# A change to a kernel

A Trainium2 kernel in Tile. Each change is traced through the code before it is run; then its result is given, and at the end why.

## The inputs

From the reference program:

~~~python
D_MODEL = 1024
BATCH = 1
SEQ = 512
DEPTH = 1
CHUNK = 64
PLE_DIM = 256
EPS = 1e-6
D_SGU = 1024
SGU_BLOCK = 128
SGU_HEADS = 8
SGU_HEAD_DIM = D_SGU // SGU_HEADS
D_CONV = 1024
CONV_WIDTH = 31
D_POOL = 1024
POOL_WINDOWS = (2, 4, 8, 16)
POOL_GROUPS = len(POOL_WINDOWS)
POOL_GROUP_DIM = D_POOL // POOL_GROUPS
N_BRANCH = 3
D_IN = 2 * D_SGU + 2 * D_CONV + D_POOL + N_BRANCH * D_MODEL
SPLITS = (2 * D_SGU, 2 * D_SGU + 2 * D_CONV, 2 * D_SGU + 2 * D_CONV + D_POOL)
D_FF = -(-8 * D_MODEL // (3 * 256)) * 256
GDN_HEADS = 4
GDN_DK = 128
GDN_DV = 128
GDN_CONV = 4
ATT_HEADS = 8
ATT_DH = 64
ATT_BAND = 9
REL_CLIP = 128
D_FF_2 = 2816
FFN_CONV = 3
KEY_A = GDN_HEADS * GDN_DK
VAL_A = GDN_HEADS * GDN_DV
WIDTH_B = ATT_HEADS * ATT_DH
IN_SIZES = (KEY_A, KEY_A, VAL_A, VAL_A, GDN_HEADS, GDN_HEADS,
            WIDTH_B, WIDTH_B, WIDTH_B, D_MODEL, D_MODEL)
IN_SPLITS = tuple(sum(IN_SIZES[:i + 1]) for i in range(len(IN_SIZES) - 1))
D_IN_2 = sum(IN_SIZES)
def setup_inputs(seed=0):
    out = dict(first_inputs(seed))
    for name, value in second_inputs(seed + 1).items():
        if name != "x":
            out[name + "_2"] = value
    return out
def setup_inputs(seed=0):
    import zlib
    import numpy as np
    out = dict(_drawn_inputs(seed))
    spreads = {}
    factors = {'g_sgu_v': 3.12,
     'b_sgu_v': 8.0,
     'b_dw': 3.539,
     'b_conv_ln': 7.383,
     'norm_mix_w_2': 8.0,
     'gdn_norm_w_2': 8.0,
     'rel_bias_2': 3.293,
     'norm_ffn_w_2': 17.074,
     'conv_ffn_b_2': 18.206,
     'norm_final_w_2': 7.466}
    for name, (base, spread) in spreads.items():
        noise = np.random.default_rng([zlib.crc32(name.encode()), seed]).standard_normal(out[name].shape)
        drawn = base * np.exp(spread * noise) if base else spread * noise
        out[name] = __import__('jax').numpy.asarray(drawn.astype(out[name].dtype))
    for name, factor in factors.items():
        out[name] = (out[name] * factor).astype(out[name].dtype)
    return out
~~~

## The kernel

This version passes the check below. Parts that the changes do not touch are left out, as marked.

~~~python
from collections import deque
from contextlib import ExitStack
import concourse.bass as bass
import concourse.tile as tile
from concourse import mybir
F32 = mybir.dt.float32
F32R = mybir.dt.float32r
I32 = mybir.dt.int32
AF = mybir.ActivationFunctionType
ALU = mybir.AluOpType
AX = mybir.AxisListType
P = 128
T = 512
D = 1024
NB = 8
NT = 4
DFF = 2816
NF = DFF // P
EPS = 1e-6
TAPS = 31
NEG = -1e30
DH_SCALE = 64 ** -0.5
DK_SCALE = 128 ** -0.5
VEC = {}
# ... lines 25 to 34 left out
NVEC = _col
def build(tc, d, out):
# ... lines 37 to 41 left out
    const = root.enter_context(tc.tile_pool(name="const", bufs=1))
    wp = root.enter_context(tc.tile_pool(name="wp", bufs=1))
    acts = root.enter_context(tc.tile_pool(name="acts", bufs=1))
    small = root.enter_context(tc.tile_pool(name="small", bufs=1))
    dram = root.enter_context(tc.tile_pool(name="dram", bufs=1, space=bass.MemoryType.DRAM))
    S = {}
    ALL = slice(0, T)
    HALVES = (slice(0, T // 2), slice(T // 2, T))
    vec = const.tile([P, NVEC], F32, name="vec")
    gin = const.tile([P, NB], F32, name="gin")
    ident = const.tile([P, P], F32, name="ident")
    ones = const.tile([P, P], F32, name="ones")
    def v(name, i=0):
        o, _ = VEC[name]
        return vec[:, o + i:o + i + 1]
    def blk(pool, tag, bufs, dt=F32, shape=(P, T)):
        return pool.tile(list(shape), dt, tag=tag, bufs=bufs, name=tag)
    def tmp():
        return blk(small, "t", 4)
    def sgt():
        return blk(small, "sg", 3)
    PS = {}
    def open_psum(name, banks):
        if PS:
            PS["stack"].close()
        PS["stack"] = ExitStack()
        PS["pool"] = PS["stack"].enter_context(
            tc.tile_pool(name=name, bufs=1, space=bass.MemoryType.PSUM, reuse_waits="tile"))
        PS["banks"] = banks
        PS["aux"] = "aux"
    def auxps(tag=None):
        tag = tag or PS["aux"]
        return PS["pool"].tile([P, T], F32, tag=tag, bufs=PS["banks"][tag], name=tag)
    def mmps():
        return auxps("mm")
    def acopy(o, i, scale=1.0):
        act.activation(out=o, in_=i, func=AF.Copy, scale=scale)
    def tt(o, a, b, op):
        dve.tensor_tensor(out=o, in0=a, in1=b, op=op)
    def ts(o, a, s1, s2, op0, op1=None):
        if op1 is None:
            dve.tensor_scalar(out=o, in0=a, scalar1=s1, scalar2=None, op0=op0)
        else:
            dve.tensor_scalar(out=o, in0=a, scalar1=s1, scalar2=s2, op0=op0, op1=op1)
    def stt(o, a, s, b, op0, op1):
        dve.scalar_tensor_tensor(out=o, in0=a, scalar=s, in1=b, op0=op0, op1=op1)
    def split(src, hi, lo):
        acopy(hi, src)
        tt(lo, src, hi.bitcast(F32), ALU.subtract)
    def split_scaled(src, g, hi, lo):
        acopy(hi, src, g)
        stt(lo, src, g, hi.bitcast(F32), ALU.mult, ALU.subtract)
    def pair(set_):
        if set_ == "A":
            return blk(acts, "xh", 8, F32R), blk(acts, "xl", 8, F32R)
        return blk(acts, "th", 8, F32R), blk(acts, "tl", 8, F32R)
    class Parts:
        def __init__(self, tiles):
            self.tiles = tiles
        def __getitem__(self, key):
            c = key[1]
            i = c.start // T
            return self.tiles[i][:, c.start - i * T:c.stop - i * T]
    def prep(src, hold=None):
        n = src.shape[-1]
        raw = wp.tile([P, D], F32, tag="raw", bufs=2, name="raw")
        nc.sync.dma_start(raw[:, :n], src)
        if hold is not None:
            hi, lo = [], []
            for c0 in range(0, n, T):
                h, l = hold(), hold()
                split(raw[:, c0:c0 + T], h, l)
                hi.append(h)
                lo.append(l)
            return Parts(hi), Parts(lo)
        hi = wp.tile([P, D], F32R, tag="whi", bufs=4, name="whi")
        lo = wp.tile([P, D], F32R, tag="wlo", bufs=4, name="wlo")
        split(raw[:, :n], hi[:, :n], lo[:, :n])
        return hi, lo
    def mm3(ps, wh, wl, xh, xl, first, last):
        pe.matmul(ps, wh, xh, start=first, stop=False)
        pe.matmul(ps, wh, xl, start=False, stop=False)
        pe.matmul(ps, wl, xh, start=False, stop=last)
    def bcast_mid(ap2, n):
        return ap2.unsqueeze(1).to_broadcast([ap2.shape[0], n, ap2.shape[1]])
    def bcast_last(ap2, n):
        return ap2.unsqueeze(2).to_broadcast([ap2.shape[0], ap2.shape[1], n])
    def v3(ap2):
        return ap2.rearrange("p (b t) -> p b t", t=P)
    def rsqrt_small(m, shape, out=None):
        it = small.tile(shape, I32, tag="rs_i", bufs=2, name="rs_i")
        y = small.tile(shape, F32, tag="rs_y", bufs=2, name="rs_y")
        t = small.tile(shape, F32, tag="rs_t", bufs=2, name="rs_t")
        ts(it, m.bitcast(I32), 1, None, ALU.logical_shift_right)
        ts(y.bitcast(I32), it, -1, 0x5F3759DF, ALU.mult, ALU.add)
        for i in range(3):
            tt(t, m, y, ALU.mult)
            stt(t, t, -0.5, y, ALU.mult, ALU.mult)
            o = y if out is None or i < 2 else out
            stt(o, t, 1.5, y, ALU.add, ALU.mult)
            y = o
        return y
    def rstd_tm(sqs, scale, c=ALL, out=None):
        b0, b1 = c.start // P, c.stop // P
        ps = auxps()
        for b in range(b0, b1):
            for i, s in enumerate(sqs):
                pe.matmul(ps[:, b - b0:b - b0 + 1], s[:, b * P:(b + 1) * P], ones[:, 0:1],
                          start=(i == 0), stop=(i == len(sqs) - 1))
        m = small.tile([P, b1 - b0], F32, tag="rs_m", bufs=2, name="rs_m")
        ts(m, ps[:, :b1 - b0], scale, EPS, ALU.mult, ALU.add)
        return rsqrt_small(m, [P, b1 - b0], out)
    def rowcast(y):
        nb = y.shape[1]
        dg = blk(*S["dg"])
        tt(v3(dg)[:, :nb], bcast_mid(ident, nb), bcast_last(y, P), ALU.mult)
        r = auxps()
        pe.matmul(r[:, :nb * P], ones, dg[:, :nb * P], start=True, stop=True)
        return r[:, :nb * P]
    class SqSum:
        def __init__(self):
            self.acc = None
        def add(self, src, c=ALL):
            sq = blk(small, "sq", 3)
            act.activation(out=sq[:, c], in_=src, func=AF.Square)
            if self.acc is None:
                assert c == ALL
                self.acc = sq
            else:
                tt(self.acc[:, c], self.acc[:, c], sq[:, c], ALU.add)
        def parts(self):
            return [self.acc]
    steps = []
    bgq = deque()
    def step(fn, chunk=None, bg=2400, hold=None):
        steps.append((chunk, fn, bg, hold))
    def emit():
        chunks = [(c, hold) for c, _, _, hold in steps if c is not None]
        pos = 0
        used = 0
        ready = deque()
        LA = 2
        for c, fn, bg, _ in steps:
            if c is not None:
                used += 1
                while pos < len(chunks) and pos < used + min(LA, used - 1):
                    ready.append(prep(*chunks[pos]))
                    pos += 1
                fn(*ready.popleft())
            else:
                fn()
            import builtins
            if not hasattr(builtins,'STEPMAP'): builtins.STEPMAP=[]
            q=[nm for nm in ('n','name','hf','k0','j') if nm in (fn.__code__.co_freevars)]
            builtins.STEPMAP.append((nc.cur_bb.bb.instructions[-1].name, fn.__qualname__.split('.')[-3]+':'+fn.__code__.co_name+str(fn.__defaults__)[:40], str(c)[:60] if c is not None else ''))
            while bg > 0 and bgq:
                cost, f = bgq.popleft()
                f()
                bg -= cost
        assert not bgq
    def flush_bg():
        while bgq:
            bgq.popleft()[1]()
    def kchunks(kb):
        kmax = 8 if kb <= 8 else -(-kb // (-(-kb // 8)))
        return [(k0, min(kb, k0 + kmax)) for k0 in range(0, kb, kmax)]
    def linear(name, nbs, kb, xs, consume, bg=2400, tag="mm"):
        for n in nbs:
            st = {}
            for k0, k1 in kchunks(kb):
                def fn(wh, wl, n=n, k0=k0, k1=k1, st=st):
                    if k0 == 0:
                        st["ps"] = auxps(tag)
                    for k in range(k0, k1):
                        xh, xl = xs(k)
                        w = slice((k - k0) * P, (k - k0 + 1) * P)
                        mm3(st["ps"], wh[:, w], wl[:, w], xh, xl, k == 0, k == kb - 1)
                    if k1 == kb:
                        consume(n, st["ps"], ALL)
                step(fn, d[name][n][:, k0 * P:k1 * P], bg)
    def linear_halves(name, nbs, kb, xs, consume, then=None, hold=None):
        held = {}
        for hf, c in enumerate(HALVES):
            for n in nbs:
                for k0, k1 in kchunks(kb):
                    def body(n=n, k0=k0, k1=k1, c=c):
                        if k0 == 0:
                            held[n, "ps"] = mmps()
                        ps = held[n, "ps"][:, :T // 2]
                        wh, wl = held[n, k0]
                        for k in range(k0, k1):
                            xh, xl = xs(k)
                            w = slice((k - k0) * P, (k - k0 + 1) * P)
                            mm3(ps, wh[:, w], wl[:, w], xh[:, c], xl[:, c], k == 0, k == kb - 1)
                        if k1 == kb:
                            consume(n, ps, c)
                    if hf == 0:
                        def fn(wh, wl, n=n, k0=k0, body=body):
                            held[n, k0] = (wh, wl)
                            body()
                        step(fn, d[name][n][:, k0 * P:k1 * P], hold=hold)
                    else:
                        step(body)
            if then is not None:
                step(lambda c=c: then(c))
    def linear_tm(name, halves, kb, xs, consume, tag2, between=None):
        for hf in halves:
            st = {}
            cuts = [0, 1] if between is not None and hf == 0 else [0]
            cuts += list(range(2, kb + 1, 2))
            for k0, k1 in zip(cuts, cuts[1:]):
                def fn(wh, wl, hf=hf, k0=k0, k1=k1, st=st):
                    if k0 == 0:
                        st["ps"] = [mmps(), mmps(), auxps(tag2), auxps(tag2)]
                    for k in range(k0, k1):
                        xh, xl = xs(k)
                        c = slice((k - k0) * T, (k - k0 + 1) * T)
                        for tb in range(NT):
                            t = slice(tb * P, (tb + 1) * P)
                            ps = st["ps"][tb]
                            pe.matmul(ps, xh[:, t], wh[:, c], start=(k == 0), stop=False)
                            pe.matmul(ps, xh[:, t], wl[:, c], start=False, stop=False)
                            pe.matmul(ps, xl[:, t], wh[:, c], start=False, stop=(k == kb - 1))
                    if k1 == kb:
                        for tb in range(NT):
                            consume(hf, tb, st["ps"][tb])
                step(fn, d[name][hf][:, k0 * T:k1 * T])
                if between is not None and (hf, k1) == (0, 6):
                    step(between)
    def xa(k):
        return S["A"][k]
    def xb(k):
        return S["B"][k]
    def to_dram(name, src):
        t = dram.tile([P, T], F32, tag=name, name=name)
        nc.sync.dma_start(t, src)
        return t
    hp = ExitStack()
    st1 = ExitStack()
    st2 = ExitStack()
    def begin():
        open_psum("ps1", {"mm": 5, "aux": 3})
        p1 = S["p1"] = st1.enter_context(tc.tile_pool(name="p1", bufs=1, reuse_waits="tile"))
        nc.sync.dma_start(gin, d["gin"])
        dve.memset(ones, 1.0)
        act.activation(out=small.tile([P, 1], F32, name="warm"), in_=ones[:, :1], func=AF.Gelu_apprx_tanh)
        S["h"] = []
        for n in range(NB):
            t = blk(p1, "vm", 8)
            (nc.scalar if n else nc.sync).dma_start(t, d["xT"][n])
            S["h"].append(t)
        S["A"], S["B"] = [], []
        S["dg"] = (p1, "dg", 1)
    def x_first(k):
        if k == len(S["B"]):
            hi, lo = pair("B")
            split_scaled(S["h"][k], gin[:, k:k + 1], hi, lo)
            S["B"].append((hi, lo))
        return S["B"][k]
    step(begin)
    def begin2():
        p1 = S["p1"]
        nc.scalar.dma_start(ident, d["ident"])
        ss = SqSum()
        for n in range(NB):
            ss.add(S["h"][n])
        S["Rtm"] = small.tile([P, NT], F32, tag="Rtm", bufs=2, name="Rtm")
        dve.tensor_copy(S["Rtm"], rstd_tm(ss.parts(), 1.0 / D))
        r = rowcast(S["Rtm"])
        for n in range(NB):
            t = tmp()
            stt(t, S["h"][n], gin[:, n:n + 1], r, ALU.mult, ALU.mult)
            hi, lo = pair("A")
            split(t, hi, lo)
            S["A"].append((hi, lo))
        nc.scalar.dma_start(vec, d["vec"])
        S["wsT"] = p1.tile([P, 8, P], F32, name="wsT")
        S["bs"] = p1.tile([P, 8, P], F32, name="bs")
        for nm in ("gv", "bv"):
            S[nm] = [blk(p1, "cv", 8) for _ in range(2)]
            for hf in range(2):
                nc.scalar.dma_start(S[nm][hf], d[nm][:, hf * T:(hf + 1) * T])
        nc.scalar.dma_start(S["wsT"], d["wsT"])
        nc.scalar.dma_start(S["bs"], d["bs"])
        nc.gpsimd.memset(S["wsT"][64:P, :, 0:64], 0.0)
        S["cv"] = [None] * NB
        S["v"] = [[None, None] for _ in range(NT)]
    def sgu_v(hf, tb, ps):
        t = blk(S["p1"], "vm", 8)
        act.activation(out=t, in_=ps, func=AF.Gelu_apprx_tanh, scale=S["Rtm"][:, tb:tb + 1])
        S["v"][tb][hf] = t
    linear_tm("w_sv", range(2), 8, x_first, sgu_v, "aux", begin2)
    def sgu_ln():
        mv = small.tile([P, NT, 2], F32, tag="mv", bufs=1, name="mv")
        for tb in range(NT):
            st = small.tile([P, 2, dve.BN_STATS_DIM], F32, tag="bst", bufs=2, name="bst")
# ... lines 338 to 340 left out
        m = small.tile([P, NT], F32, tag="rs_m", bufs=2, name="rs_m")
        ts(m, mv[:, :, 1], EPS, None, ALU.add)
        y = rsqrt_small(m, [P, NT])
        for hf in range(2):
            for tb in range(NT):
                t = S["v"][tb][hf]
                ts(t, t, mv[:, tb, 0:1], y[:, tb:tb + 1], ALU.subtract, ALU.mult)
                tt(t, t, S["gv"][hf], ALU.mult)
                tt(t, t, S["bv"][hf], ALU.add)
        S["B"] = [None] * NB
    step(sgu_ln)
    def conv_gate(n, ps, c):
        S["csig"] = sgt()
        act.activation(out=S["csig"], in_=ps, func=AF.Sigmoid)
    def conv_a(n, ps, c):
        h = blk(S["p1"], "hc", 2)
        tt(h, ps, S["csig"], ALU.mult)
        acc = S["cv"][n] = blk(S["p1"], "cv", 8)
        def first():
            act.activation(out=acc, in_=h, func=AF.Identity, scale=v("w_dw", n * TAPS + TAPS - 1),
                           bias=v("b_dw", n))
        bgq.append((0, first))
        for s in range(1, TAPS):
            def tap(s=s):
                stt(acc[:, s:], h[:, :T - s], v("w_dw", n * TAPS + TAPS - 1 - s), acc[:, s:],
                    ALU.mult, ALU.add)
            bgq.append((640, tap))
        if n == 1:
            def sum0():
                S["cs"] = blk(S["p1"], "cs", 1)
                tt(S["cs"], S["cv"][0], S["cv"][1], ALU.add)
            bgq.append((600, sum0))
        elif n > 1:
            bgq.append((600, lambda: tt(S["cs"], S["cs"], acc, ALU.add)))
    def conv_ln():
        flush_bg()
        mu = auxps()
        pe.matmul(mu, ones, S["cs"], start=True, stop=True)
        ss = SqSum()
        for n in range(NB):
            stt(S["cv"][n], mu, -1.0 / D, S["cv"][n], ALU.mult, ALU.add)
            ss.add(S["cv"][n])
        r = rowcast(rstd_tm(ss.parts(), 1.0 / D))
        for n in range(NB):
            tt(S["cv"][n], S["cv"][n], r, ALU.mult)
# ... lines 386 to 401 left out
    def gate(n, ps, c):
        S["sig"] = sgt()
        act.activation(out=S["sig"], in_=ps, func=AF.Sigmoid)
    S["mg"] = [None] * NB
    def br_a(n, ps, c):
        S["mg"][n] = blk(S["p1"], "vm", 8)
        tt(S["mg"][n], ps, S["sig"], ALU.mult)
# ... lines 409 to 430 left out
    def pool_mm(n, ps, c):
        hi, lo = pair("B")
        split_scaled(ps, v("s_pool", n), hi, lo)
        S["B"][n] = (hi, lo)
    def br_c(n, ps, c):
        t = tmp()
        tt(t, ps, S["sig"], ALU.mult)
        tt(S["mg"][n], S["mg"][n], t, ALU.add)
    def pmm(gi):
        return [("w_pool", 2 * gi + i, 2, lambda k, gi=gi: S["pl"][2 * gi + k], pool_mm) for i in range(2)]
    seq = [("w_su", n, 8, xa, sgu_u) for n in range(NB)]
    for n in range(NB):
# ... lines 443 to 450 left out
    for i, (name, n, kb, xs, consume) in enumerate(seq):
        if i in conv_at:
            linear("w_cg", [conv_at.index(i)], 8, xa, conv_gate)
            linear("w_ca", [conv_at.index(i)], 8, xa, conv_a)
        linear(name, [n], kb, xs, consume)
    step(conv_ln)
    S["sg1"] = [None] * NB
    def gate1(n, ps, c):
        S["sg1"][n] = blk(S["p1"], *(("hc", 2), ("z", 2), ("s", 2), ("ph", 4))[n // 2])
        act.activation(out=S["sg1"][n], in_=ps, func=AF.Sigmoid)
    def conv_split():
        for n in range(NB):
            hi, lo = pair("B")
            split(S["cv"][n], hi, lo)
            S["B"][n] = (hi, lo)
    step(conv_split)
    linear("w_g1", range(NB), 8, xa, gate1)
    def br_b(n, ps, c):
        if n == 0:
            S["A"] = [None] * NB
        t = tmp()
        tt(t, ps, S["sg1"][n], ALU.mult)
        tt(t, t, S["mg"][n], ALU.add)
        hi, lo = pair("A")
        split(t, hi, lo)
        S["A"][n] = (hi, lo)
    linear("w_conv_out", range(NB), 8, xb, br_b)
    def load_h():
        st1.close()
        S["hp"] = hp.enter_context(tc.tile_pool(name="hp", bufs=1, reuse_waits="tile"))
        S["pf"] = st2.enter_context(tc.tile_pool(name="pf", bufs=1, reuse_waits="tile"))
        S["dg"] = (S["pf"], "dg", 1)
        for n in range(NB):
            S["h"][n] = blk(S["hp"], "h", 8)
            nc.scalar.dma_start(S["h"][n], d["xT"][n])
        S["p"] = []
        for k in range(2):
            t = tmp()
            nc.scalar.dma_start(t, d["pT"][k])
            hi, lo = blk(S["pf"], "fh", 14, F32R), blk(S["pf"], "fh", 14, F32R)
            split(t, hi, lo)
            S["p"].append((hi, lo))
    step(load_h)
    def post(gname, new):
        def fn(n, ps, c):
            if n == 0:
                S["y"] = {}
                S["ss"] = SqSum()
            if n not in S["y"]:
                S["y"][n] = new()
            acopy(S["y"][n][:, c], ps, v(gname, n))
            S["ss"].add(ps, c)
        return fn
    w_out_post = post("g_mix_post", lambda: blk(S["pf"], "fh", 14))
    S["R"] = None
    def to_ffn(c):
        r = rowcast(rstd_tm(S["ss"].parts(), 1.0 / D, c))
        if c.start == 0:
            S["B"] = [pair("B") for _ in range(NB)]
            S["R"] = blk(small, "R", 1)
            S["ss2"] = SqSum()
            S["ss2"].acc = blk(small, "sq", 3)
        for n in range(NB):
            y, h = S["y"][n][:, c], S["h"][n][:, c]
            tt(y, y, r, ALU.mult)
            tt(h, h, y, ALU.add)
            hi, lo = S["B"][n]
            split_scaled(h, v("g_ffn_pre", n), hi[:, c], lo[:, c])
        for n in range(NB):
            h = S["h"][n][:, c]
            if n == 0:
                act.activation(out=S["ss2"].acc[:, c], in_=h, func=AF.Square)
            else:
                S["ss2"].add(h, c)
        acopy(S["R"][:, c], rowcast(rstd_tm(S["ss2"].parts(), 1.0 / D, c)))
        if c.start:
            S["f"] = [None] * NF
            S["sigs"] = {}
    linear("w_out", range(5), 8, xa, w_out_post)
    linear_halves("w_out", range(5, NB), 8, xa, w_out_post, to_ffn,
                  hold=lambda: blk(S["pf"], "fl", 14, F32R))
    S["pd"] = [None] * NB
    def ple_p(n, ps, c):
        t = tmp()
        acopy(t, ps)
        S["pd"][n] = to_dram(f"pd{n}", t)
    linear("w_ple", range(NB), 2, lambda k: S["p"][k], ple_p)
    def f_pair(j, set_):
        if j >= 8:
            return blk(S["pf"], "fh", 14, F32R), blk(S["pf"], "fl", 14, F32R)
        return pair(set_)
    def f_in(n, ps, c):
        R = S["R"][:, c]
        j = n % NF
        if n < NF:
            if j not in S["sigs"]:
                S["sigs"][j] = sgt()
            t = S["sigs"][j][:, c]
            tt(t, ps, R, ALU.mult)
            act.activation(out=t, in_=t, func=AF.Silu)
            tt(t, t, R, ALU.mult)
        else:
            t = tmp()[:, c]
            tt(t, ps, S["sigs"][j][:, c], ALU.mult)
            if S["f"][j] is None:
                S["f"][j] = f_pair(j, "A")
            hi, lo = S["f"][j]
            split(t, hi[:, c], lo[:, c])
    order = [n for j in range(NF) for n in (j, NF + j)]
    linear_halves("w_ffn_in", order[:3], 8, xb, f_in)
    linear("w_ffn_in", order[3:], 8, xb, f_in)
    ffn_post = post("g_ffn_post", lambda: blk(acts, "th", 8))
    S["xd"] = [None] * NB
    def to_ple(c):
        r = rowcast(rstd_tm(S["ss"].parts(), 1.0 / D, c))
        if c.start == 0:
            S["A"] = [pair("A") for _ in range(NB)]
        for n in range(NB):
            y, h = S["y"][n][:, c], S["h"][n][:, c]
            tt(y, y, r, ALU.mult)
            tt(h, h, y, ALU.add)
            hi, lo = S["A"][n]
            split(h, hi[:, c], lo[:, c])
    linear("w_ffn_out", range(NB - 1), NF, lambda k: S["f"][k], ffn_post)
    linear_halves("w_ffn_out", [NB - 1], NF, lambda k: S["f"][k], ffn_post, to_ple)
    def ple_gate(n, ps, c):
        if n == 0 and c.start == 0:
            S["B"] = [None] * NB
            S["pw"] = {}
            S["ss"] = SqSum()
            S["ss"].acc = blk(small, "sq", 3)
        if n not in S["pw"]:
            S["pw"][n] = blk(S["pf"], "fh", 14)
            nc.sync.dma_start(S["pw"][n], S["pd"][n])
            S["B"][n] = pair("B")
        pw = S["pw"][n][:, c]
# ... lines 587 to 593 left out
        if n == 0:
            act.activation(out=S["ss"].acc[:, c], in_=h, func=AF.Square)
        else:
            S["ss"].add(h, c)
        if c.stop == T:
            S["xd"][n] = to_dram(f"xd{n}", S["h"][n])
    linear_halves("w_ple_gate", range(3), 8, xa, ple_gate)
    linear("w_ple_gate", range(3, NB), 8, xa, ple_gate)
    st3 = ExitStack()
    def to_second():
# ... lines 604 to 607 left out
        p = S["p2"] = st3.enter_context(tc.tile_pool(name="p2", bufs=1, reuse_waits="tile"))
        S["dg"] = (p, "GY0", 1)
        S["Rtm"] = small.tile([P, NT], F32, tag="Rtm", bufs=2, name="Rtm")
        dve.tensor_copy(S["Rtm"], rstd_tm(S["ss"].parts(), 1.0 / D))
        S["R"] = blk(small, "R", 1)
        acopy(S["R"], rowcast(S["Rtm"]))
        S["gm"] = p.tile([P, 10, P], F32, name="gm")
# ... lines 615 to 617 left out
        S["A"] = [None] * NB
    step(to_second)
    S["g"] = [None] * 12
    S["l2"] = [None] * 4
    S["gd"] = {}
    def gdn_small(wh, wl):
        PS["aux"] = "g0"
        w16 = S["p2"].tile([P, NB, 16], F32R, name="w16")
# ... lines 626 to 628 left out
        for k in range(NB):
            xh, xl = xb(k)
            pe.matmul(ps16[:16], w16[:, k, :], xh, start=(k == 0), stop=False)
            pe.matmul(ps16[:16], w16[:, k, :], xl, start=False, stop=(k == NB - 1))
        r16 = blk(S["p2"], "GY0", 1)
        acopy(r16[:16], ps16[:16])
        sel = S["p2"].tile([16, 8], F32, name="sel")
# ... lines 636 to 639 left out
        G = S["gd"]
        def sm(name, e=4):
            G[name] = S["p2"].tile([P, NT, e], F32, name="gs_" + name)
            return G[name]
        def vv(name):
            o, _ = VEC[name]
            return vec[:, o:o + 16].rearrange("p (b e) -> p b e", e=4)
# ... lines 647 to 651 left out
        tt(z, z, vv("dt_bias_2"), ALU.add)
        stt(e, z, -1.0, z, ALU.mult, ALU.min)
        act.activation(out=e, in_=e, func=AF.Exp)
        ts(u, e, 2.0, None, ALU.add)
        dve.reciprocal(out=u, in_=u)
        tt(u, u, e, ALU.mult)
        tt(dd, u, u, ALU.mult)
        ts(l, dd, 1.0 / 19, None, ALU.mult)
        for c in range(17, 1, -2):
            stt(l, l, 1.0 / c, dd, ALU.add, ALU.mult)
        stt(l, l, 1.0, u, ALU.add, ALU.mult)
        ts(l, l, 2.0, None, ALU.mult)
        stt(l, z, 0.0, l, ALU.max, ALU.add)
        act.activation(out=e, in_=vv("a_log_2"), func=AF.Exp)
        stt(g, l, -1.0, e, ALU.mult, ALU.mult)
        gm = S["gm"]
        pc = auxps()
# ... lines 669 to 673 left out
        dve.tensor_copy(Gc, pg)
        ts(nG, pg, -1.0, None, ALU.mult)
        dve.tensor_copy(off, pc[:, 16:32].rearrange("p (b e) -> p b e", e=4))
        tt(bg, Gc, off, ALU.add)
        act.activation(out=bg, in_=bg, func=AF.Exp)
        stt(bg, bg, -1.0, beta, ALU.mult, ALU.mult)
    def gdn_qkv(n, ps, c):
        w = lambda k: v("conv_qkv_w_2", n * 4 + k)
        u = tmp()
        tt(u, ps, S["R"], ALU.mult)
        t = S["g"][n] = blk(S["p2"], "g", 9)
        acopy(t, u, w(3))
        for s in range(1, 4):
            stt(t[:, s:], u[:, :T - s], w(3 - s), t[:, s:], ALU.mult, ALU.add)
        act.activation(out=t, in_=t, func=AF.Silu)
        if n < 4:
            PS["aux"] = f"g{n % 2}"
            sq = blk(S["p2"], f"GZt{n % 2}", 1)
            act.activation(out=sq, in_=t, func=AF.Square)
            y = S["l2"][n] = small.tile([P, NT], F32, name=f"l2_{n}")
            rstd_tm([sq], 1.0, out=y)
            ts(y, y, DK_SCALE, None, ALU.mult)
    S["zd"] = [None] * 4
    def za(n, ps, c):
        t = sgt()
        tt(t, ps, S["R"], ALU.mult)
        act.activation(out=t, in_=t, func=AF.Silu)
        S["zd"][n] = to_dram(f"zd{n}", t)
    HB = [slice(b * P, (b + 1) * P) for b in range(NT)]
    def gdn_tools(hd):
        PS["aux"] = f"g{hd % 2}"
        S["dg"] = (S["p2"], f"GY{hd % 2}", 1)
        def gt(name):
            return blk(S["p2"], f"G{name}{hd % 2}", 1)
        def col(t, b):
            return t[:, b, hd:hd + 1]
        def flip(dst, src):
            ps = auxps()
            for b in range(NT):
                pe.transpose(ps[:, HB[b]], src[:, HB[b]], ident)
            acopy(dst, ps)
        return gt, col, flip
    def sq_norm(hd, x, scale, by=None):
        ss = small.tile([P, NT], F32, tag=f"ss{hd % 2}", bufs=1, name="ss")
        sq = blk(S["p2"], f"Gdec{hd % 2}", 1)
        for b in range(NT):
            act.activation(out=sq[:, HB[b]], in_=x[:, HB[b]], func=AF.Square, accum_out=ss[:, b:b + 1])
        if by is None:
            ts(ss, ss, scale, EPS, ALU.mult, ALU.add)
            return rsqrt_small(ss, [P, NT])
        stt(ss, ss, scale, by, ALU.mult, ALU.mult)
        tt(ss, ss, by, ALU.mult)
        ts(ss, ss, EPS, None, ALU.add)
        y = rsqrt_small(ss, [P, NT])
        tt(y, y, by, ALU.mult)
        return y
    def gdn_first(hd):
        G, gm = S["gd"], S["gm"]
        q, k, vf = S["g"][hd], S["g"][4 + hd], S["g"][8 + hd]
        B = HB
        gt, col, flip = gdn_tools(hd)
        gb = auxps()
        for b in range(NT):
            pe.matmul(gb[:, B[b]], col(G["g"], b).to_broadcast([P, P]), gm[:, 0, :], start=True, stop=True)
        gam = gt("gam")
        for b in range(NT):
            act.activation(out=gam[:, B[b]], in_=gb[:, B[b]], func=AF.Exp, bias=col(G["off"], b))
        km, vm = gt("km"), gt("vm")
        flip(km, k)
        s = sq_norm(hd, km, 1.0)
        bk, bgk, bv = (small.tile([P, NT], F32, tag=f"{x}{hd % 2}", bufs=1, name=x) for x in ("bk", "bgk", "bv"))
        tt(bv, G["beta"][:, :, hd], s, ALU.mult)
        tt(bk, bv, s, ALU.mult)
        tt(bgk, G["bg"][:, :, hd], s, ALU.mult)
        tt(bgk, bgk, s, ALU.mult)
        gl = small.tile([P, NT], F32, tag=f"gl{hd % 2}", bufs=1, name="gl")
        dve.tensor_copy(gl, v3(gam)[:, :, P - 1])
        kds = small.tile([P, NT], F32, tag=f"kds{hd % 2}", bufs=1, name="kds")
        tt(kds, v3(gb)[:, :, P - 1], G["Gc"][:, :, hd], ALU.subtract)
        act.activation(out=kds, in_=kds, func=AF.Exp)
        dec, dect = gt("dec"), gt("dect")
        stt(v3(dec), v3(gb), -1.0, bcast_mid(gm[:, 1, :], NT), ALU.mult, ALU.add)
        tt(v3(dect), v3(gb), bcast_mid(gm[:, 2, :], NT), ALU.add)
        for b in range(NT):
# ... lines 758 to 761 left out
        for b in range(NT):
            stt(dec[:, B[b]], kk[:, B[b]], bk[:, b:b + 1], dec[:, B[b]], ALU.mult, ALU.mult)
        for b in range(NT):
            act.activation(out=dect[:, B[b]], in_=dect[:, B[b]], func=AF.Exp, bias=col(G["nG"], b))
# ... lines 766 to 769 left out
        tt(q, q, gam, ALU.mult)
        flip(vm, vf)
        G[hd] = (dec, dect, gl, kds, km, vm, bgk, bv)
    def gdn_second(hd):
        G, gm = S["gd"], S["gm"]
        q = S["g"][hd]
        B = HB
        gt, col, flip = gdn_tools(hd)
        A, PT, gl, kds, km, vm, bgk, bv = G[hd]
        Z, Zt = gt("Z"), gt("Zt")
        tt(v3(Zt), v3(A), bcast_mid(gm[:, 3, :], NT), ALU.mult)
        tt(v3(Zt), v3(Zt), bcast_mid(ident, NT), ALU.add)
        flip(Z, Zt)
        for lv in range(5):
# ... lines 784 to 786 left out
            Y = gt("Y")
# ... lines 788 to 816 left out
        W = gt("dec")
# ... lines 818 to 851 left out
    def att_qk(n, ps, c):
        S["at"][n] = blk(acts, "xh" if n < 4 else "xl", 8)
        tt(S["at"][n], ps, S["R"], ALU.mult)
    def att_v(hf, tb, ps):
        S["vb"][tb] = blk(S["p2"], "at", 4)
        acopy(S["vb"][tb], ps, S["Rtm"][:, tb:tb + 1])
    def attention():
        st = {}
        def scores(h, qb):
# ... lines 861 to 871 left out
            nm = small.tile([P, 1], F32, tag="nm", bufs=2, name="nm")
            sm = small.tile([P, 1], F32, tag="sm", bufs=2, name="sm")
# ... lines 874 to 878 left out
        def values(h, qb, z):
            pr = slice((h % 2) * 64, (h % 2) * 64 + 64)
            n = (qb + 1) * P
            if h % 2 == 0 and qb == 0:
                st["ao"] = blk(S["p2"], "ao", 1)
            pt = auxps("att")
            for kb in range(qb + 1):
                c = slice(kb * P, (kb + 1) * P)
                pe.transpose(pt[:, c], z[:, c], ident)
            pT = blk(S["p2"], "ap", 2)
            acopy(pT[:, :n], pt[:, :n])
            po = auxps("att")
# ... lines 891 to 893 left out
            acopy(st["ao"][pr, qb * P:n], po[pr, :P])
            if h % 2 == 1 and qb == NT - 1:
                hi, lo = S["A"][4 + h // 2] = pair("A")
                split(st["ao"], hi, lo)
        prev = None
        for h in range(8):
            for qb in range(NT):
                z = scores(h, qb)
                if prev is not None:
                    values(*prev)
                prev = (h, qb, z)
        values(*prev)
    S["sd"] = [None] * 16
    def gates2(n, ps, c):
        t = sgt()
        tt(t, ps, S["R"], ALU.mult)
        S["sd"][n] = to_dram(f"sd{n}", t)
    def gdn_qkv_steps(hd):
        linear("w_qkv", [hd, 4 + hd, 8 + hd], 8, xb, gdn_qkv)
    for n in range(8):
        linear("w_qkb", [n], 8, xb, att_qk, tag="mm" if n % 4 < 2 else "g1")
    linear_tm("w_vb", range(1), 8, xb, att_v, "att")
    step(attention)
    linear("w_za", range(4), 8, xb, za)
    step(gdn_small, d["w_ba"][0])
    gdn_qkv_steps(0)
    step(lambda: gdn_first(0))
    gdn_qkv_steps(1)
    step(lambda: gdn_first(1))
    gdn_qkv_steps(2)
    gdn_qkv_steps(3)
    step(lambda: gdn_second(0))
    step(lambda: gdn_first(2))
    step(lambda: gdn_second(1))
    step(lambda: gdn_first(3))
    step(lambda: gdn_second(2))
    step(lambda: gdn_second(3))
    linear("w_gab", range(16), 8, xb, gates2)
    def load_gate(i):
        sg = blk(S["p2"], "g", 9)
        nc.sync.dma_start(sg, S["sd"][i])
        act.activation(out=sg, in_=sg, func=AF.Sigmoid)
        return sg
    def mix_a(n, ps, c):
        sg = load_gate(n)
        S["mx"] = blk(S["p2"], "g", 9)
        tt(S["mx"], ps, sg, ALU.mult)
    def mix_b(n, ps, c):
        if n == 0:
            S["B"] = [None] * NB
        sg = load_gate(8 + n)
        tt(sg, ps, sg, ALU.mult)
        tt(sg, sg, S["mx"], ALU.add)
        hi, lo = pair("B")
        split(sg, hi, lo)
        S["B"][n] = (hi, lo)
    for n in range(NB):
        linear("w_branch_a", [n], 4, xa, mix_a)
        linear("w_branch_b", [n], 4, lambda k: S["A"][4 + k], mix_b, tag="att")
    hp2 = ExitStack()
    st4 = ExitStack()
    def reload_x():
        st3.close()
        open_psum("ps3", {"mm": 5, "aux": 3})
        S["hp"] = hp2.enter_context(tc.tile_pool(name="hp2", bufs=1, reuse_waits="tile"))
        S["pf"] = st4.enter_context(tc.tile_pool(name="pf2", bufs=1, reuse_waits="tile"))
        for n in range(NB):
            S["h"][n] = blk(S["hp"], "h", 8)
            nc.scalar.dma_start(S["h"][n], S["xd"][n])
        S["dg"] = (S["pf"], "dg", 1)
        S["ss"] = SqSum()
        S["A"] = [None] * NB
        S["f"] = [None] * NF
    step(reload_x)
    def resid(n, ps, c):
        h = S["h"][n][:, c]
        tt(h, ps, h, ALU.add)
        S["ss"].add(h, c)
    def resid_split(n, ps, c):
        h = S["h"][n]
        tt(h, ps, h, ALU.add)
        hi, lo = pair("A")
        split_scaled(h, v("norm_ffn_w_2", n), hi, lo)
        S["A"][n] = (hi, lo)
        S["ss"].add(h)
    linear("w_out_2", range(NB), 8, xb, resid_split)
    def up_rows():
        S["R"] = blk(small, "R", 1)
        acopy(S["R"], rowcast(rstd_tm(S["ss"].parts(), 1.0 / D)))
        S["ss"] = SqSum()
    step(up_rows)
    def u_in(n, ps, c):
        w = lambda k: v("conv_ffn_w_2", n * 3 + k)
        u = tmp()
        tt(u, ps, S["R"], ALU.mult)
        t = sgt() if n < NF else tmp()
        act.activation(out=t, in_=u, func=AF.Identity, scale=w(2), bias=v("conv_ffn_b_2", n))
        for s in (1, 2):
            stt(t[:, s:], u[:, :T - s], w(2 - s), t[:, s:], ALU.mult, ALU.add)
        if n < NF:
            S["sig"] = t
            act.activation(out=t, in_=t, func=AF.Silu)
        else:
            tt(t, t, S["sig"], ALU.mult)
            hi, lo = S["f"][n - NF] = f_pair(n - NF, "B")
            split(t, hi, lo)
    linear("w_up_2", order, 8, xa, u_in)
    def finish(c):
        r = rowcast(rstd_tm(S["ss"].parts(), 1.0 / D, c))
        for n in range(NB):
            t = tmp()[:, c]
            stt(t, S["h"][n][:, c], v("norm_final_w_2", n), r, ALU.mult, ALU.mult)
            (nc.sync if n % 2 == 0 else nc.scalar).dma_start(out[n][:, c], t)
        if c.start:
            st4.close()
            hp2.close()
    linear("w_down_2", range(NB - 1), NF, lambda k: S["f"][k], resid)
    linear_halves("w_down_2", [NB - 1], NF, lambda k: S["f"][k], resid, finish)
    emit()
    PS["stack"].close()
    root.close()
def _pack(w):
    import numpy as np
    k, n = w.shape
    return np.ascontiguousarray(
        w.reshape(k // P, P, n // P, P).transpose(2, 1, 0, 3).reshape(n // P, P, k))
def _pack_tm(w):
    import numpy as np
    k, n = w.shape
    return np.ascontiguousarray(
        w.reshape(k // P, P, n // T, T).transpose(2, 1, 0, 3).reshape(n // T, P, k // P * T))
def layout(inputs):
    import numpy as np
    g = {k: np.asarray(a) for k, a in inputs.items()}
    a = {}
    a["xT"] = np.ascontiguousarray(g["x"][0].T).reshape(NB, P, T)
    a["pT"] = np.ascontiguousarray(g["p"][0, 0].T).reshape(2, P, T)
    w = g["w_in"][0]
    a["w_su"] = _pack(w[:, 0:1024])
# ... lines 1033 to 1053 left out
    a["w_up_2"] = _pack(g["w_up_2"][0])
    a["w_down_2"] = _pack(g["w_down_2"][0])
    vec = np.zeros((P, NVEC), np.float32)
    def put(name, x):
        o, n = VEC[name]
        vec[:, o:o + n] = x
# ... lines 1060 to 1066 left out
    put("a_log_2", np.tile(g["a_log_2"][0], 4)[None, :])
    put("dt_bias_2", np.tile(g["dt_bias_2"][0], 4)[None, :])
# ... lines 1069 to 1092 left out
def program(nc, arrays):
    args = {
        name: nc.dram_tensor(f"in_{name}", a.shape, mybir.dt.from_np(a.dtype), kind="ExternalInput").ap()
        for name, a in arrays.items()
    }
    out = nc.dram_tensor("out_0", (NB, P, T), F32, kind="ExternalOutput").ap()
    with tile.TileContext(nc) as tc:
        build(tc, args, out)
def kernel(**inputs):
    import numpy as np
    import concourse.bacc as bacc
    from concourse.bass_utils import run_bass_kernel_spmd
    arrays = layout(inputs)
    nc = bacc.Bacc("TRN2", target_bir_lowering=False, num_devices=1)
    program(nc, arrays)
    r = run_bass_kernel_spmd(nc, [{f"in_{k}": a for k, a in arrays.items()}], core_ids=[0])
    y = r.results[0]["out_0"].reshape(D, T)
    return np.ascontiguousarray(y.T).reshape(1, T, D)
~~~

## The check

Each version is built for the chip and then run in the instruction-level simulator with its race detector on. The run must end, and the outputs must be finite and agree with the reference within bounds. A version can fail by a data race, a semaphore race, a deadlock, NaN or inf, wrong values, a read of memory that it has not written, or a refusal by the build. The simulator fills memory that was never written with NaN and refuses most reads of bytes that still belong to an earlier tile. Tile gives a tile its slot at its first write; tiles of one tag take their slots in the order in which the code first writes them, while other ready work may be reordered; a deadlock over slots is found when the kernel is built. The race detector takes semaphore waits and drains, with what follows from them, as order. Queue order serves between TensorE's matmuls and transposes, except in the row-tile case below; on another engine it does not order a compute instruction's write after an earlier compute instruction's read, whatever the distance. It also counts as data races, when nothing orders them, two engines on one PSUM bank and 32-partition quadrant, reads included; two matmuls from different row tiles of one tiling mode into one bank and quadrant; and two Pool instructions in which different Q7 cores both read or both write the same 16 partitions, the cores being counted from each operand's start partition. A wait on an engine's compute instruction covers its earlier compute instructions. Most reads of SBUF or PSUM bytes last written under another tensor's name are refused, padding included.

## Change 1, to the kernel above

~~~diff
--- before.py
+++ after.py
@@ -1,5 +1,6 @@
 from collections import deque
 from contextlib import ExitStack
+from itertools import cycle
 import concourse.bass as bass
 import concourse.tile as tile
 from concourse import mybir
@@ -133,14 +134,18 @@
         y = small.tile(shape, F32, tag="rs_y", bufs=2, name="rs_y")
         t = small.tile(shape, F32, tag="rs_t", bufs=2, name="rs_t")
         ts(it, m.bitcast(I32), 1, None, ALU.logical_shift_right)
-        ts(y.bitcast(I32), it, -1, 0x5F3759DF, ALU.mult, ALU.add)
-        for i in range(3):
-            tt(t, m, y, ALU.mult)
-            stt(t, t, -0.5, y, ALU.mult, ALU.mult)
-            o = y if out is None or i < 2 else out
-            stt(o, t, 1.5, y, ALU.add, ALU.mult)
-            y = o
-        return y
+        ts(y.bitcast(I32), it, -1, 0x5F1FFFF9, ALU.mult, ALU.add)
+        tt(t, m, y, ALU.mult)
+        stt(t, t, -1.0, y, ALU.mult, ALU.mult)
+        stt(y, t, 2.38924456, y, ALU.add, ALU.mult)
+        c = 0.703952253
+        tt(t, m, y, ALU.mult)
+        stt(t, t, c * c, y, ALU.mult, ALU.mult)
+        ts(y, y, 0.375 * c, None, ALU.mult)
+        stt(t, t, -10.0 / 3, t, ALU.add, ALU.mult)
+        out = y if out is None else out
+        stt(out, t, 5.0, y, ALU.add, ALU.mult)
+        return out
     def rstd_tm(sqs, scale, c=ALL, out=None):
         b0, b1 = c.start // P, c.stop // P
         ps = auxps()
@@ -161,16 +166,19 @@
     class SqSum:
         def __init__(self):
             self.acc = None
-        def add(self, src, c=ALL):
+            self.last = []
+        def add(self, src, c=ALL, last=False):
             sq = blk(small, "sq", 3)
             act.activation(out=sq[:, c], in_=src, func=AF.Square)
-            if self.acc is None:
+            if last:
+                self.last = [sq]
+            elif self.acc is None:
                 assert c == ALL
                 self.acc = sq
             else:
                 tt(self.acc[:, c], self.acc[:, c], sq[:, c], ALU.add)
         def parts(self):
-            return [self.acc]
+            return [self.acc] + self.last
     steps = []
     bgq = deque()
     def step(fn, chunk=None, bg=2400, hold=None):
@@ -239,7 +247,7 @@
                         def fn(wh, wl, n=n, k0=k0, body=body):
                             held[n, k0] = (wh, wl)
                             body()
-                        step(fn, d[name][n][:, k0 * P:k1 * P], hold=hold)
+                        step(fn, d[name][n][:, k0 * P:k1 * P], hold=hold and hold(n))
                     else:
                         step(body)
             if then is not None:
@@ -287,9 +295,8 @@
         act.activation(out=small.tile([P, 1], F32, name="warm"), in_=ones[:, :1], func=AF.Gelu_apprx_tanh)
         S["h"] = []
         for n in range(NB):
-            t = blk(p1, "vm", 8)
-            (nc.scalar if n else nc.sync).dma_start(t, d["xT"][n])
-            S["h"].append(t)
+            S["h"].append(blk(p1, "vm", 8))
+        nc.sync.dma_start(S["h"][0], d["xT"][0])
         S["A"], S["B"] = [], []
         S["dg"] = (p1, "dg", 1)
     def x_first(k):
@@ -297,6 +304,9 @@
             hi, lo = pair("B")
             split_scaled(S["h"][k], gin[:, k:k + 1], hi, lo)
             S["B"].append((hi, lo))
+        if k == 0 and len(S["B"]) == 1:
+            for n in range(1, NB):
+                nc.scalar.dma_start(S["h"][n], d["xT"][n])
         return S["B"][k]
     step(begin)
     def begin2():
@@ -528,7 +538,7 @@
             S["sigs"] = {}
     linear("w_out", range(5), 8, xa, w_out_post)
     linear_halves("w_out", range(5, NB), 8, xa, w_out_post, to_ffn,
-                  hold=lambda: blk(S["pf"], "fl", 14, F32R))
+                  hold=lambda n: lambda: blk(S["pf"], "fl", 14, F32R))
     S["pd"] = [None] * NB
     def ple_p(n, ps, c):
         t = tmp()
@@ -702,7 +712,6 @@
     HB = [slice(b * P, (b + 1) * P) for b in range(NT)]
     def gdn_tools(hd):
         PS["aux"] = f"g{hd % 2}"
-        S["dg"] = (S["p2"], f"GY{hd % 2}", 1)
         def gt(name):
             return blk(S["p2"], f"G{name}{hd % 2}", 1)
         def col(t, b):
@@ -968,7 +977,7 @@
     def resid(n, ps, c):
         h = S["h"][n][:, c]
         tt(h, ps, h, ALU.add)
-        S["ss"].add(h, c)
+        S["ss"].add(h, c, last=(n == NB - 1))
     def resid_split(n, ps, c):
         h = S["h"][n]
         tt(h, ps, h, ALU.add)
@@ -999,16 +1008,21 @@
             split(t, hi, lo)
     linear("w_up_2", order, 8, xa, u_in)
     def finish(c):
+        if c.start == 0:
+            S["o"] = [tmp() if n % 2 else blk(acts, ("xh", "xl")[n // 2 % 2], 8) for n in range(NB)]
         r = rowcast(rstd_tm(S["ss"].parts(), 1.0 / D, c))
         for n in range(NB):
-            t = tmp()[:, c]
+            t = S["o"][n][:, c]
             stt(t, S["h"][n][:, c], v("norm_final_w_2", n), r, ALU.mult, ALU.mult)
             (nc.sync if n % 2 == 0 else nc.scalar).dma_start(out[n][:, c], t)
         if c.start:
             st4.close()
             hp2.close()
-    linear("w_down_2", range(NB - 1), NF, lambda k: S["f"][k], resid)
-    linear_halves("w_down_2", [NB - 1], NF, lambda k: S["f"][k], resid, finish)
+    def hold_last(n):
+        tags = cycle(("xh", "xl"))
+        return (lambda: blk(acts, next(tags), 8, F32R)) if n == NB - 1 else None
+    linear("w_down_2", range(NB - 2), NF, lambda k: S["f"][k], resid)
+    linear_halves("w_down_2", [NB - 2, NB - 1], NF, lambda k: S["f"][k], resid, finish, hold_last)
     emit()
     PS["stack"].close()
     root.close()
~~~

### Trace

1. The hunks in order.
- `cycle` is imported.
- `rsqrt_small`: new seed constant and a new refinement on `rs_i`, `rs_y`, `rs_t`, `out`.
- `SqSum`: `last` keeps one `sq` tile (bufs 3) apart, and `parts()` then returns two tiles.
- `linear_halves`: `hold` becomes a function of n.
- `begin` and `x_first`: the loads of `h[1..7]` (tag `vm`) move to `x_first(0)`.
- The `w_out` hold is wrapped in one more lambda.
- `gdn_tools` no longer sets `S["dg"]`.
- `resid` passes `last` for n = 7.
- `finish`: output tiles `S["o"]` come from tags `t`, `xh`, `xl`. `w_down_2` halves cover n = 6, 7, with n = 7 held in `xh`/`xl`.

2. `rsqrt_small` values. Is the result accurate? With seed y0, `t = -m*y0*y0` and `y = (t + 2.38924456)*y0`, so the first estimate is c*y with c = 0.70395. Test m = 1: bits 0x3F800000 shifted give 0x1FC00000, and 0x5F1FFFF9 minus that is 0x3F5FFFF9 = 0.875. Then (2.38924 - 0.765625)*0.875*0.70395 = 1.00008. The second stage forms t = m*(cy)^2, scales y to 0.375*c*y, then `(t - 10/3)*t + 5`. At t = 1 this is 8/3, and 8/3*0.375 = 1. It is the series (15 - 10t + 3t^2)/8, whose error is cubic in the first error. A first error near 1e-3 leaves about 1e-9. The seed passes through fp32, since the Trainium skill ("VectorE: DVE Perf Modes") gives exact integers only below 2^24. That costs up to about 64 bit patterns, under 1e-5 relative, which the refinement removes. `t` is read from the unscaled y before `ts(y, y, 0.375 * c, ...)`, in code order. `out` is written once, last.

3. Moved x loads. `x_first(0)`: `k == len(S["B"])` appends, so the length is 1 and the seven DMAs are traced. `x_first(1)` comes in the next step and reads `h[1]` after its DMA. In hf = 1, `x_first(0)` finds length 8 and loads nothing again. `vm` tiles are first written in order 0..7, filling 8 slots. `begin2` runs after k1 = 6 and finds all eight written.

4. `hold`. `hold and hold(n)` gives None for calls without hold. For `w_out` it gives the old inner lambda. `hold_last(6)` returns None.

5. `S["dg"]`. It is read only in `rowcast`. Printed calls: `to_second` sets it to `GY0` itself, and `reload_x` sets it before `up_rows`. The middle of `gdn_first` and `gdn_second` is left out, so a use there cannot be seen. Such a use would still find a valid tag in the open `p2`.

6. Weight slots in `w_down_2`. `kchunks(22)`: ceil(22/8) = 3 and kmax = 8, giving (0,8), (8,16), (16,22). Widths are 1024, 1024, 768. The n = 6 chunks take three `whi` and three `wlo` slots of 4 and keep them until the second half. They are the last users of those tags, because n = 7 goes to the hold. With lookahead 2, the third n = 6 chunk needs the slot of the second n = 5 chunk (order: 5b, 5c, 6a, 6b, then 6c), whose matmuls are traced earlier. Three held fit in four.

7. The held n = 7 chunks. `for c0 in range(0, n, T)` gives c0 = 0 and 512 for each chunk, and `h, l = hold(), hold()` with one cycle per step puts h in `xh` and l in `xl`. That is 6 tiles per tag, of 8. The earlier holders are `S["A"]` from `resid_split`, last read in `w_up_2`. In that phase `f_pair(.., "B")` uses `th`/`tl` and `fh`/`fl`, so `xh` and `xl` are free.

8. Width of the third chunk. Does `split(raw[:, c0:c0 + T], h, l)` stay inside what was loaded? For `w_out`, kb = 8 and n = 1024, so both pieces are full. For chunk (16,22), `src` is `d[name][7][:, 2048:2816]` and n = 768. The load is `nc.sync.dma_start(raw[:, :n], src)`, which writes columns 0..767 of this `raw` tile. The second trip has c0 = 512 and slices `raw[:, 512:1024]`. The tile is [P, 1024], so the slice is in bounds, and its shape [128, 512] matches h and l, which leaves the build nothing to refuse. But `acopy(hi, src)` and then `tt(lo, src, ...)` read columns 768..1023, which nothing wrote under this tile. The path without hold clips with `raw[:, :n]`, and the held path has no such clip. `raw` has `bufs=2`. The two previous preps are chunks (0,8) and (8,16) of n = 7, each 1024 wide, so either slot holds an earlier tile's bytes in 768..1023. The simulator refuses such a read. It happens on every schedule. The matmuls use only columns up to 767 (`w` for k = 21 is 640:768, piece 1, columns 128:256), so the fault lies in the split's read, not in the values.

9. Does a slot deadlock come first, at build? `S["o"]`: n = 0, 4 give `n // 2 % 2` = 0, tag `xh`. n = 2, 6 give 1, tag `xl`. Each tag then has 6 + 2 = 8 live tiles, exactly `bufs`. Odd n take four `tmp()` tiles, and `t` has 4 slots. Between the two `finish` calls run the second half's matmuls and `resid`, and inside `finish` `rstd_tm` and `rowcast`, none of which takes `tmp()`. All fit.

10. `sq` slots. `up_rows` makes a new `SqSum`, and n = 0 sets `acc` with c == ALL, holding one slot. n = 6 in half 0 takes a tile, freed after its add. n = 7 takes `last`, freed after the `rstd_tm` matmuls of `finish`. Half 1 repeats this with new tiles. At most three are live. `last` is written at `[:, c]`, and `rstd_tm` reads blocks b0..b1 of that same half: 0..1, then 2..3 from the replaced tile.

11. PSUM in `rstd_tm` with two parts. For each b, i = 0 has `start` and i = 1 accumulates into the same column before b+1 starts. The Trainium skill ("PSUM — Partial Sum Buffer") states that a starting matmul clears the written-bits of the bank but not the data, so finished columns survive. `mm` has 5 banks, and each body takes one and releases it at `resid`.

12. Output writes. `S["o"][n][:, c]` is written by `stt` and then read by a DMA of the same half. The second half writes other columns of the same tile, and Tile tracks both.

13. Weighing. The arithmetic, the slot counts and the moved loads close. One fault is certain: the held split of the 768-wide chunk reads `raw[:, 768:1024]`, still an earlier tile's data. No build refusal or deadlock was found ahead of it. The run is expected to stop at that `acopy` near the end of `w_down_2`.

Verdict before the run: it reads memory that it has not written, or goes out of bounds (chance of passing: 5 in 100).

### Result

The version read memory that it had not written, or went out of bounds.

~~~text
RuntimeError: Attempt to read data for sbuf tensor raw_14679 (id: 2175) accessed memory that's potentially conflicting with
  - raw_14613 (line 108, 
~~~

## Trying a fix

Step 8 found it. `raw_14679` fits the 768-column chunk (16,22) of n = 7, whose second held `split` reads columns 768 to 1023; `raw_14613`, allocated at line 108, is likely the slot's earlier tile. The message is cut there. The repair must stop the piece at `n`.

~~~diff
--- before.py
+++ after.py
@@ -112,5 +112,6 @@
             for c0 in range(0, n, T):
                 h, l = hold(), hold()
-                split(raw[:, c0:c0 + T], h, l)
+                e = min(T, n - c0)
+                split(raw[:, c0:c0 + e], h[:, :e], l[:, :e])
                 hi.append(h)
                 lo.append(l)
~~~

For the 768-wide chunk the second piece gives e = 256, so `split` reads only columns 512 to 767, which the DMA wrote. Blocks k = 20 and 21 read columns 0 to 255 of the held piece, all written. Full chunks keep e = 512, and no slot is added. The remaining risk is a fault in `finish`, whose `xh` and `xl` count is exactly eight, or in the new reciprocal root. Both recount cleanly, so a pass is likely. Chance of passing: 92 in 100.

The patched version passed the check.

The run confirms that stopping each held piece at the loaded width removes the refused read, and that no second failure stood behind it in the simulator; the patched version was not run on a chip. The patch cures the fault. It adds no wait or slot and gives up no part of the change, since full pieces keep their 512 columns. The pass does not prove each hunk alone.

## Why change 1 failed

The deciding rule is the check's: most reads of SBUF or PSUM bytes last written under another tensor's name are refused, even where no later instruction uses the result. The held path had the same unclipped line before the change. It was safe because only `w_out` used a hold, with kb = 8, so its one chunk per block was 1024 wide and cut into two full pieces. By the code only the checker objects: the stale values would land in columns 256..511 of h and l, which the matmuls for k = 20, 21 do not read (not run on a chip).

The trace in hindsight. The trace's forecast was right. Step 8 decided it, by comparing the loaded columns with the slice, and it also noted that the matmuls do not use the stale ones. The patched version differs from the failing one in the clip alone, so its pass supports, for this check, the new `rsqrt_small` (step 2), the slot counts 6 + 2 = 8 and 4 of 4 (step 9), the `sq` count (step 10) and the two-part accumulation (step 11). One detail of step 11 is false: not each body takes a bank of `mm`, but only the body with `k0 == 0`; the three chunks of one n and one half share that bank until `resid`. This leaves the bank count within its limit. Step 5 left open the left-out lines of `gdn_first` and `gdn_second`; the pass shows that the removed `S["dg"]` line did no harm there.

To carry over. When a change routes a new caller through a helper that cuts a loaded tile into fixed-width pieces, recompute the width of every chunk, the last above all, and compare each piece's slice with the columns the DMA wrote.
